# A change to a kernel

A Trainium2 kernel in raw Bass. Each change is traced through the code before it is run; then its result is given, and at the end why.

## The inputs

From the reference program:

~~~python
D_MODEL = 1024
BATCH = 1
SEQ = 512
DEPTH = 2
HEAD_DIM = 64
D_FF = 4 * D_MODEL
RMS_EPS = 1e-6
RWKV_HEADS = 8
RWKV_WIDTH = RWKV_HEADS * HEAD_DIM
RWKV_DECAY_LORA = 64
RWKV_A_LORA = 64
RWKV_GATE_LORA = 128
RWKV_GN_EPS = 6.4e-4
RWKV_SIZES = (RWKV_WIDTH, RWKV_WIDTH, RWKV_WIDTH, RWKV_DECAY_LORA, RWKV_A_LORA, RWKV_GATE_LORA)
RWKV_COLS = sum(RWKV_SIZES)
GDN_HEADS = 8
GDN_WIDTH = GDN_HEADS * HEAD_DIM
GDN_CONV = 4
GDN_CHUNK = 64
GDN_SIZES = (3 * GDN_WIDTH, GDN_HEADS, GDN_HEADS, GDN_WIDTH)
GDN_COLS = sum(GDN_SIZES)
EVEN_COLS = RWKV_COLS + GDN_COLS
EVEN_MIX_WIDTH = RWKV_WIDTH + GDN_WIDTH
DSA_HEADS = 8
DSA_KV_HEADS = 2
DSA_GROUP = DSA_HEADS // DSA_KV_HEADS
DSA_WIDTH = DSA_HEADS * HEAD_DIM
IDX_HEADS = 8
IDX_DIM = 64
DSA_TOPK_MAX = 256
DSA_Q_BLOCK = 128
MOBA_HEADS = 8
MOBA_WIDTH = MOBA_HEADS * HEAD_DIM
MOBA_BLOCK = 256
MOBA_TOPK = 3
MOBA_Q_BLOCK = 32
ODD_COLS = sum(ODD_SIZES)
ODD_MIX_WIDTH = DSA_WIDTH + MOBA_WIDTH
~~~

The reference program's inputs, by name, type and shape:

~~~text
x: float32 [1, 512, 1024]
norm1_g: float32 [2, 1024]
norm2_g: float32 [2, 1024]
mlp_w1: float32 [2, 1024, 4096]
mlp_w2: float32 [2, 4096, 1024]
ev_w_in: float32 [1, 1024, 3856]
ev_w_out: float32 [1, 1024, 1024]
rwkv_mu: float32 [1, 1792]
rwkv_w0: float32 [1, 512]
rwkv_w2: float32 [1, 64, 512]
rwkv_a0: float32 [1, 512]
rwkv_a2: float32 [1, 64, 512]
rwkv_g2: float32 [1, 128, 512]
rwkv_k_k: float32 [1, 512]
rwkv_k_a: float32 [1, 512]
rwkv_r_k: float32 [1, 8, 64]
rwkv_lnx_w: float32 [1, 512]
rwkv_lnx_b: float32 [1, 512]
gdn_conv_w: float32 [1, 4, 1536]
gdn_a_log: float32 [1, 8]
gdn_dt_bias: float32 [1, 8]
gdn_norm_w: float32 [1, 64]
od_w_in: float32 [1, 1024, 2888]
od_w_out: float32 [1, 1024, 1024]
dsa_q_norm: float32 [1, 64]
dsa_k_norm: float32 [1, 64]
idx_k_ln_w: float32 [1, 64]
idx_k_ln_b: float32 [1, 64]
moba_q_norm: float32 [1, 64]
moba_k_norm: float32 [1, 64]
~~~

## The kernel

This version passes the check below. Parts that the changes do not touch are left out, as marked.

~~~python
from contextlib import ExitStack, contextmanager
import numpy as np
import concourse.bass as bass
from concourse import mybir
F32 = mybir.dt.float32
F32R = mybir.dt.float32r
I32 = mybir.dt.int32
ALU = mybir.AluOpType
ACT = mybir.ActivationFunctionType
AX = mybir.AxisListType
P = 128
SEQ = 512
D = 1024
DFF = 4096
HD = 64
KT = D // P
TT = SEQ // P
W = SEQ
NH = 8
PAIRS = NH // 2
# ... lines 21 to 25 left out
USLOT = UW + NH
# ... lines 27 to 42 left out
        self.eng, self.sem, self.n, self.loops = eng, sem, 0, []
# ... lines 44 to 64 left out
def trunk_kernel(nc, a, out):
    ctx = ExitStack()
    with ctx:
        def sem(name):
            return ctx.enter_context(nc.semaphore(name))
        ARENA, PARTS = 53000, 28224
        X_HI, PW_HI, X_LO = 6696, 12968, 46704
        with nc.sbuf_tensor("below_x_hi", [P, X_HI], F32), nc.sbuf_tensor("x_hi", [P, KT, W], F32R) as PH, \
                nc.sbuf_tensor("below_pw", [P, PW_HI - X_HI - KT * W], F32), \
                nc.sbuf_tensor("pw_hi", [P, 3, KT, P], F32R) as PWH, nc.sbuf_tensor("pw_lo", [P, 3, KT, P], F32R) as PWL:
            pass
        lower = ctx.enter_context(nc.sbuf_tensor("lower", [P, PARTS], F32))
        with nc.sbuf_tensor("below_x_lo", [P, X_LO - PARTS], F32), nc.sbuf_tensor("x_lo", [P, KT, W], F32R) as PL:
# ... lines 78 to 82 left out
        AH, AL, HL, HH = (parts(n_, 1, KT, W)[:, 0] for n_ in ("a_hi", "a_lo", "h_lo", "h_hi"))
        WH, WL = parts("w_hi", 2, KT, USLOT), parts("w_lo", 2, KT, USLOT)
        ps = ctx.enter_context(nc.psum_tensor("ps", [P, 8, 512], F32))
        bank = [ps[:, i, :] for i in range(8)]
# ... lines 87 to 101 left out
        XT = grid(carve(KT * W), KT, W)
        o_const = carve(4 * P)
        CONST = flat(o_const, 4 * P)
        IDENT, ONES, HEADS2, INCL = (flat(o_const + i * P, P) for i in range(4))
# ... lines 106 to 123 left out
        BETA, GLOG, GTMP, GCUM = by_chunk(NH), by_chunk(NH), by_chunk(NH), by_chunk(NH)
# ... lines 125 to 149 left out
        XIN = grid(o_gqkv, TT, D)
        PR, PR2 = flat(o_z, P), flat(o_z + P, P)
        SQ = [None] + [grid(o_ring + 4 * W, KT, W)] * 3
# ... lines 153 to 158 left out
        JUNK, DIAG, ABF = flat(o_g, D), flat(o_bon, W), flat(o_gqkv + 8 * W, W)
        SQ_KK, SQ_GQ = [SQ_KKS[:, c * W:(c + 1) * W] for c in range(4)], [Z[:, c, :] for c in range(4)]
        SQ_GK = [WA, GD, G2, LW2]
        HALVES = (slice(0, HD), slice(HD, P))
# ... lines 163 to 214 left out
        RSW = [flat(o_score + 4 * W + i * P, P) for i in range(3)]
        assert o_score + 4 * W + 3 * P <= PARTS
        OUTT = grid(work, TT, D)
# ... lines 218 to 227 left out
        bank_filled, bank_read = sem("bank_filled"), sem("bank_read")
# ... lines 229 to 247 left out
        q_out, q_m1, q_m2 = [71, 214], [80, 223], [88, 231]
# ... lines 249 to 253 left out
        q_fin = 287
        VIW = P + NH
        u_out, u_mlp = [0, 48], [4, 52]
        u_ikv, u_iq, u_kv, u_dq, u_mq, u_mk, u_mv = 36, 37, 39, 40, 42, 44, [46, 47]
        (dma_gain, dma_par, dma_late, dma_out, ident, consts, squares, rms, h_ready, topk_rounds,
         pads_zero, lora_shifted, lora_act, conv_out, conv_used, kk_ready, sq_grp, rs_grp, bonus_in, gate_in, gate_ln,
         glog_ready, gcum_ready, l0_dve, l0_act, mix_ready, h1_ready, h_hi, h_lo, mix_hi, mix_lo, hi_ready,
         lo_ready, h1_sq, h1_hi, sq_sum, p_filled, pw_hi, pw_lo, p_hi, p_lo, token_sq, diag_ready) = (sem(n) for n in (
             "dma_gain dma_par dma_late dma_out ident consts squares rms h_ready topk_rounds "
# ... lines 263 to 269 stand in the diff
        (f_grow, f_kt, f_vr, f_vg, f_btok, f_ktok, f_kk, f_bd, f_kd, f_mkv, f_ks, f_u, f_y,
         f_qs, f_sr, f_sg, f_or, f_og, f_tr, f_tg) = (sem(n) for n in (
             "f_grow f_kt f_vr f_vg f_btok f_ktok f_kk f_bd f_kd f_mkv f_ks f_u f_y "
             "f_qs f_sr f_sg f_or f_og f_tr f_tg").split())
        (e_diff, e_dn, e_up, e_ra, e_kb, e_gtri, e_dsub, e_dt, r_kt, r_vr, r_vg, r_btok, r_ktok,
         r_kk, r_lt, r_rbm, r_kd, r_mkv, r_x1, r_ks, r_u, r_y, r_rs, e_state, e_og, e_oc,
         e_sqg, e_sqr, e_var, e_ln, e_rstd, e_on, r_tr, r_tg) = (sem(n) for n in (
             "e_diff e_dn e_up e_ra e_kb e_gtri e_dsub e_dt r_kt r_vr r_vg r_btok r_ktok "
             "r_kk r_lt r_rbm r_kd r_mkv r_x1 r_ks r_u r_y r_rs e_state e_og e_oc "
             "e_sqg e_sqr e_var e_ln e_rstd e_on r_tr r_tg").split())
        (inv_m, inv_q0, inv_x, inv_xm, inv_y, inv_t, inv_q, inv_done) = (sem(n) for n in (
# ... lines 281 to 290 stand in the diff
        VALUES, SUMS = 7, 6
        def slope(b, p):
            return float(np.float32(2.0) ** np.float32(-0.5 * (2 * (b % PAIRS * 2 + p) + b // PAIRS + 1)))
        MIXED = (4, 5, 6, 7, 0, 1, 2, 3)
        LAST_OR, SPARE = 2, (2, 0)
        def sums_to(n):
            return (0, 0, KT - 1, 2 * KT - 4, 3 * KT - 5)[n]
        def rows_of(n):
            return n % TT, slice((n % TT) * P, (n % TT + 1) * P), P * (n % TT + 1)
# ... lines 300 to 307 left out
        x_rows = a["x"][0].rearrange("(t p) d -> p t d", p=P)
# ... lines 309 to 311 left out
        def _(sp):
            def rows(dst, vec):
                sp.dma_start(dst, vec).then_inc(dma_par, 16)
            def parameters():
# ... lines 316 to 327 left out
                for dst, vec in ((ALOG, a["gdn_a_log"].broadcast_to([P, NH])),
                                 (DTB, a["gdn_dt_bias"].broadcast_to([P, NH])),
                                 (LW2[0:HD, :], a["rwkv_w2"][0]), (LW2[HD:P, :], a["rwkv_a2"][0]),
                                 (G2, a["rwkv_g2"][0])):
                    sp.dma_start(dst, vec).then_inc(dma_late, 16)
            for u, (_, _, col, w) in enumerate(tiles):
                if u >= 2:
# ... lines 335 to 341 stand in the diff
                if u >= 2:
                    sp.wait_ge(lo_ready, dyn + (u - 1))
            def load_raw(u, cols, at=0):
                sp.dma_start(RAW[:, u % 2, :, at:at + cols.shape[-1]], kmaj(cols))\
                  .then_inc(raw_full[u % 2], 16)
            def w_out(l):
# ... lines 348 to 351 left out
            def mlp(l):
                w1, w2 = a["mlp_w1"][l], a["mlp_w2"][l].rearrange("(r p) n -> p r n", p=P)
                with sp.Fori(0, 4) as i:
                    for v in range(8):
                        u = u_mlp[l] + v
# ... lines 357 to 359 left out
                        else:
                            sp.dma_start(RAW[:, u % 2, :, 0:UW], w2[:, bass.ds(i * 8, 8), (v - 4) * UW:(v - 3) * UW])\
                              .then_inc(raw_full[u % 2], 16)
            sp.wait_ge(inv_done, 2 * TT)
            sp.wait_ge(f_mkv, TT)
# ... lines 365 to 367 left out
            for half in range(2):
                load_raw(u_ikv, od[:, OD_IK:OD_IK + HD], at=half * HD)
# ... lines 370 to 377 left out
            for g in range(2):
                for half in range(2):
                    load_raw(u_kv, od[:, OD_K + g * HD:OD_K + (g + 1) * HD], at=(2 * g + half) * HD)
            for u0, col in ((u_dq, 0), (u_mq, OD_MQ), (u_mk, OD_MQ + 512)):
                for v in range(2):
                    columns(u0 + v, col + v * UW)
            for v in range(2):
                columns(u_mv[v], OD_MV + v * UW)
# ... lines 386 to 394 stand in the diff
                if q >= 8:
                    pe.wait_ge(bank_read, dyn + (q - 7))
                return bank[q % 8]
            def keep_busy(o, n):
                for _ in range(n):
                    pe.matmul(o, ONES, CONST, start=True, stop=True)
            def norm(n):
                o = take(q_norm[n])
                pe.wait_ge(sq_sum, sums_to(n + 1))
                pe.matmul(o[:, :], ONES, SQ[n][:, 0, :], start=True, stop=False)
                for k in range(KT - 2, KT):
                    pe.wait_ge(squares, KT * (n - 1) + k + 1)
                    mm = pe.matmul(o[:, :], ONES, SQ[n][:, k, :], start=False, stop=(k == KT - 1))
                mm.then_inc(bank_filled, 1)
            def products(o, pairs, waits=None):
                n_ = len(pairs)
                for i_, (k, wh, wl, xh, xl) in enumerate(pairs):
                    if waits is not None:
                        waits[0](k)
                    pe.matmul(o, wh, xh, start=(i_ == 0), stop=False)
                    pe.matmul(o, wl, xh, start=False, stop=False)
                for i_, (k, wh, wl, xh, xl) in enumerate(pairs):
                    if waits is not None:
                        waits[1](k)
                    mm = pe.matmul(o, wh, xl, start=False, stop=(i_ == n_ - 1))
                return mm
            def bank_of(q):
                if q >= 8:
                    pe.wait_ge(p_read[readers[q - 8]], p_reads(q - 8))
                return bank[q % 8]
            def tile(u):
# ... lines 426 to 428 left out
                products(o[0:w, :], [(k, PWH[:, u % 3, k, 0:w], PWL[:, u % 3, k, 0:w], PH[:, k, :], PL[:, k, :])
                                     for k in range(KT)]).then_inc(p_filled, 1)
            def first_tiles():
# ... lines 432 to 438 left out
                for u in range(2):
                    for k in range(KT):
                        pe.wait_ge(p_read[0], p_reads(pq["x"] + k))
                        mm = pe.matmul(o[u], PWH[:, u, k, :], PL[:, k, :], start=False, stop=(k == KT - 1))
                    mm.then_inc(p_filled, 1)
            def head_sums0(name, squared):
                for c in range(4):
                    pe.matmul(bank_of(pq[name] + c), HEADS2, squared[c], start=True, stop=True).then_inc(p_filled, 1)
            pe.wait_ge(ident, 1)
# ... lines 448 to 455 stand in the diff
                mm.then_inc(p_filled, 1)
            first_tiles()
            o = bank_of(pq["norm"])
            pe.wait_ge(diag_ready, 1)
            for i in range(TT):
                mm = pe.matmul(o[:, i * P:(i + 1) * P], ONES, DIAG[:, i * P:(i + 1) * P], start=True, stop=True)
            mm.then_inc(p_filled, 1)
            o = bank_of(pq["par1"])
            pe.wait_ge(dma_par, 16 * (N_PAR - 2))
            pe.transpose(o[:, 0:NPC], PR[0:NPC, :], IDENT[0:NPC, 0:NPC])
            pe.transpose(o[:, P:P + 7], PR2[0:7, :], IDENT[0:7, 0:7]).then_inc(p_filled, 1)
# ... lines 467 to 469 left out
            pe.wait_ge(p_read[0], p_reads(pq["ab"]))
            for i in range(TT):
                mm = pe.transpose(o[:, 16 * i:16 * i + 16], ABF[0:16, i * P:(i + 1) * P], IDENT[0:16, 0:16])
            mm.then_inc(p_filled, 1)
# ... lines 474 to 491 left out
            for part in HALVES:
                for i, rows in enumerate(HALVES):
                    mm = pe.matmul(o[part, 64 + 32 * i:96 + 32 * i], HEADS2[:, rows], wide(GLOG),
                                   start=True, stop=True)
            mm.then_inc(p_filled, 1)
# ... lines 497 to 515 left out
            pe.wait_ge(p_read[0], p_reads(pq["Z"]))
            def turn(b, src, done):
                for j in range(PAIRS):
                    mm = pe.transpose(bank[b][:, j * P:(j + 1) * P], src[:, j, :], IDENT)
                mm.then_inc(done, 1)
            def toks(s, k):
                return slice(s * P + k * HD, s * P + (k + 1) * HD)
            def head_products(s, b, lhs, span, done):
                two = span.rearrange("p (a n) -> p a n", a=2)
                for j in range(PAIRS):
                    for k, first in ((0, 0), (1, 0), (0, 1), (1, 1)):
# ... lines 527 to 529 left out
                        mm = pe.matmul(ps[HALVES[k], b + p, j * P:(j + 1) * P].rearrange("p (a t) -> p a t", a=2),
                                       lhs[part, j, toks(s, k)], two[part, :, at:at + HD], start=True, stop=True)
                mm.then_inc(done, 1)
            def both_halves(b, mats, vals, start):
                for h_ in range(NH):
                    j, q = h_ // 2, h_ % 2
                    for part in HALVES:
                        mm = pe.matmul(ps[part, b, h_ * HD:(h_ + 1) * HD], mats[part, j, q, :], vals[part, j, q, :],
                                       start=(start and h_ == 0), stop=True, skip_group_check=True)
                return mm
            def one_half(k, b, mats, vals):
                part = HALVES[k]
                for h_ in range(NH):
                    j, q = h_ // 2, h_ % 2
                    mm = pe.matmul(ps[part, b, h_ * HD:(h_ + 1) * HD], mats[part, j, q, :], vals[part, j, q, :],
                                   start=True, stop=True)
                return mm
            def by_state(s, k, col, lhs, state, b=4):
                for j in range(PAIRS):
                    for p in range(2):
                        mm = pe.matmul(ps[HALVES[k], b + p, col + j * HD:col + (j + 1) * HD],
                                       lhs[HALVES[p], j, toks(s, k)], state[HALVES[p], j, :], start=True, stop=True)
                return mm
# ... lines 553 to 619 left out
            def state_sums(s, k, reads_above=True):
# ... lines 621 to 623 left out
                def outer(b, lhs, rhs, start):
                    for j in range(PAIRS):
                        for p in range(2):
                            mm = pe.matmul(ps[HALVES[p], b, j * HD:(j + 1) * HD], lhs[part, j, p, :],
                                           rhs[part, j, p, :], start=(start and j == 0), stop=True,
                                           skip_group_check=True)
                    return mm
# ... lines 631 to 635 left out
            def half_added(k, b, mats, vals):
                part = HALVES[k]
                for h_ in range(NH):
                    j, q = h_ // 2, h_ % 2
                    mm = pe.matmul(ps[part, b, h_ * HD:(h_ + 1) * HD], mats[part, j, q, :], vals[part, j, q, :],
                                   start=False, stop=True, skip_group_check=True)
                return mm
# ... lines 643 to 720 left out
            pe.wait_ge(bank_read, Q0)
            pe.sem_inc(bank_filled, Q0)
            def split_unit(u, q, xh, xl, dyn_u=0, dyn_q=0, waits=None, ks=tuple(range(KT))):
                pe.wait_ge(lo_ready, dyn_u + (u + 1))
                for b in range(2):
                    cols = slice(b * P, (b + 1) * P)
                    products(take(q + b, dyn_q)[:, :],
                             [(k, WH[:, u % 2, k, cols], WL[:, u % 2, k, cols], xh[:, k, :], xl[:, k, :])
                              for k in ks], waits if b == 0 else None).then_inc(bank_filled, 1)
# ... lines 730 to 735 stand in the diff
                        split_unit(u_mlp[l] + v, q_m1[l] + 2 * v, AH, AL, i * 8, i * 16)
                    hidden = (lambda k: pe.wait_ge(h1_hi, i * 8 + (32 * l + k + 1)),
                              lambda k: pe.wait_ge(h1_ready, i * 8 + (32 * l + 4 + k + 1)))
                    for v in range(4):
                        split_unit(u_mlp[l] + 4 + v, q_m2[l] + 2 * v, HH, HL, i * 8, i * 16,
                                   hidden if v == 0 else None)
                n, u = 2 * l + 1, u_mlp[l]
                pe.wait_ge(lo_ready, u + 1)
                sums, tile0, tile1 = take(q_norm[n]), take(q_m1[l]), take(q_m1[l] + 1)
                for k in range(KT):
                    pe.wait_ge(h_hi, KT * (n - 1) + k + 1)
                    for b, o in enumerate((tile0, tile1)):
                        cols = slice(b * P, (b + 1) * P)
                        pe.matmul(o[:, :], WH[:, u % 2, k, cols], AH[:, k, :], start=(k == 0), stop=False)
                        pe.matmul(o[:, :], WL[:, u % 2, k, cols], AH[:, k, :], start=False, stop=False)
                pe.wait_ge(sq_sum, sums_to(n + 1))
                pe.matmul(sums[:, :], ONES, SQ[n][:, 0, :], start=True, stop=True).then_inc(bank_filled, 1)
                for b, o in enumerate((tile0, tile1)):
                    cols = slice(b * P, (b + 1) * P)
                    for k in range(KT):
                        pe.wait_ge(h_lo, KT * (n - 1) + k + 1)
                        mm = pe.matmul(o[:, :], WH[:, u % 2, k, cols], AL[:, k, :], start=False,
# ... lines 758 to 765 stand in the diff
                mlp(l)
            projected(0, HH, HL, (lambda k: pe.wait_ge(mix_hi, MIXED.index(k) + 1),
                                  lambda k: pe.wait_ge(mix_lo, MIXED.index(k) + 1)), MIXED)
            norm(2)
            keep_busy(take(q_norm[2] + 1)[:, :], 5)
            u = u_ikv
            pe.wait_ge(lo_ready, u + 1)
            products(take(q_ik)[:, :], [(k, WH[:, u % 2, k, 0:P], WL[:, u % 2, k, 0:P], HH[:, k, :],
                                         HL[:, k, :]) for k in range(KT)], normed_split(2)).then_inc(bank_filled, 1)
            def token_major(o, i, wh, wl):
                rows = slice(i * P, (i + 1) * P)
                return products(o, [(k, HH[:, k, rows], HL[:, k, rows], wh[:, k, :], wl[:, k, :])
                                    for k in range(KT)])
            for v in range(2):
                o = take(q_v + v)
                for i in range(2):
                    mm = token_major(o[:, i * VIW:(i + 1) * VIW], 2 * v + i, WH[:, u % 2, :, P:USLOT],
                                     WL[:, u % 2, :, P:USLOT])
                mm.then_inc(bank_filled, 1)
            def unit_tile(u, b, q):
                cols = slice(b * P, (b + 1) * P)
                pe.wait_ge(lo_ready, u + 1)
                products(take(q)[:, :], [(k, WH[:, u % 2, k, cols], WL[:, u % 2, k, cols], HH[:, k, :], HL[:, k, :])
                                         for k in range(KT)]).then_inc(bank_filled, 1)
            def mv(v):
                u = u_mv[v]
                pe.wait_ge(lo_ready, u + 1)
                for i in range(TT):
                    token_major(take(q_mv[v * TT + i])[:, 0:UW], i, WH[:, u % 2, :, 0:UW],
                                WL[:, u % 2, :, 0:UW])\
                        .then_inc(bank_filled, 1)
            def index_products(i):
                for hh in range(NH):
                    p, j = hh % 2, hh // 2
                    pe.matmul(take(q_idx[(i - 1) * NH + hh])[:, 0:P * (i + 1)],
                              L1[p * HD:(p + 1) * HD, 16 + j, i * P:(i + 1) * P],
                              L1[p * HD:(p + 1) * HD, 20, 0:P * (i + 1)],
                              start=True, stop=True).then_inc(bank_filled, 1)
            pe.wait_ge(bank_read, q_ik + 1)
            pe.matmul(take(q_ikm)[:, :], HEADS2, L1[:, 20, :], start=True, stop=True).then_inc(bank_filled, 1)
            split_unit(u_iq, q_iq[0], HH, HL)
            pe.wait_ge(n_sq, 1)
            pe.matmul(take(q_ikv)[:, :], HEADS2, SQ1[0][:, 0, :], start=True, stop=True).then_inc(bank_filled, 1)
            split_unit(u_iq + 1, q_iq[2], HH, HL)
            pe.wait_ge(n_used, 1)
            pe.wait_ge(bank_read, q_iq[3] + 1)
# ... lines 812 to 815 left out
            def head_sums(n, q, x):
                pe.wait_ge(n_sq, n)
                for t in range(x.shape[1]):
                    pe.matmul(take(q + t)[:, :], HEADS2, x[:, t, :], start=True, stop=True)\
                        .then_inc(bank_filled, 1)
            for v in range(2):
                split_unit(u_dq + v, q_dq[2 * v], HH, HL)
            head_sums(2, q_k2n, SQK)
            split_unit(u_mq, q_mq[0], HH, HL)
            head_sums(3, q_dqn, SQ1[0])
            split_unit(u_mq + 1, q_mq[2], HH, HL)
            split_unit(u_mk, q_mk[0], HH, HL)
            head_sums(4, q_mqn, SQ1[1])
            split_unit(u_mk + 1, q_mk[2], HH, HL)
# ... lines 830 to 833 left out
            pe.wait_ge(bank_read, q_out[1])
            def scores(n):
                i, rows, wdt = rows_of(n)
                b = n // TT
                for p in range(2):
                    if n >= 2:
                        pe.wait_ge(at_z, 2 * (n - 2) + p + 1)
                    part = slice(p * HD, (p + 1) * HD)
                    pe.matmul(bank[n % 2 * 2 + p][:, 0:wdt], L1[part, b, rows], L1[part, 8 + b, 0:wdt],
                              start=True, stop=True).then_inc(at_qk, 1)
            def turned(n):
                i, rows, wdt = rows_of(n)
                for p in range(2):
                    pe.wait_ge(at_p, 2 * n + p + 1)
                    if n >= 1:
                        pe.wait_ge(at_pt[p], n)
                    for s in range(i + 1):
                        mm = pe.transpose(bank[4 + p][:, s * P:(s + 1) * P],
                                          ZB[n % NZ][:, p, s * P:(s + 1) * P], IDENT)
                    mm.then_inc(at_t, 1)
            def values(b):
                if b >= 1:
                    pe.wait_ge(at_pv, b)
                for p in range(2):
                    pe.wait_ge(at_pt[p], TT * (b + 1))
                for s in range(TT):
                    for p in range(2):
                        mm = pe.matmul(bank[VALUES][p * HD:(p + 1) * HD, s * P:W],
# ... lines 862 to 864 left out
                mm.then_inc(at_o, 1)
            def row_sums(n):
                i, rows, _ = rows_of(n)
                pe.wait_ge(at_rw, n + 1)
                if i == 0 and n >= TT:
                    pe.wait_ge(at_rb, n // TT)
                mm = pe.transpose(bank[SUMS][:, rows], RSW[n % 3], IDENT)
                mm.then_inc(at_rs, 1)
# ... lines 873 to 880 left out
                    if n > LAG:
                        row_sums(n - LAG - 1)
                    if n - LAG >= TT and (n - LAG) % TT == 0:
                        values((n - LAG) // TT - 1)
            row_sums(STEPS - 1)
            values(2 * PAIRS - 1)
# ... lines 887 to 900 stand in the diff
            def filled(q, dyn=0):
                act.wait_ge(bank_filled, dyn + (q + 1))
            def src(q):
                return bank[q % 8]
# ... lines 905 to 911 stand in the diff
                    act.activation(SQ[n][:, k, :], XT[:, k, :], ACT.Square).then_inc(squares, 1)
                    if n % 2 == 1:
                        act.activation(AH[:, k, :], XT[:, k, :], ACT.Copy,
                                       scale=pc("norm2", n // 2 * KT + k)).then_inc(h_hi, 1)
                    between(k)
                filled(q_norm[n])
                act.wait_ge(bank_read, q_norm[n])
                act.activation(RS[n], src(q_norm[n])[:, :], ACT.Ln, bias=RMS_EPS, scale=1.0 / D)\
                   .then_inc(bank_read, 1)
                act.wait_ge(bank_read, q_norm[n] + 1)
                act.activation(RS[n], RS[n], ACT.Exp, scale=-0.5).then_inc(rms, 1)
            def weight_hi(u, dyn=0, q_done=None, dyn_q=0):
                act.wait_ge(raw_full[u % 2], dyn + raw_count(u))
                if q_done is not None:
                    filled(q_done, dyn_q)
                w = unit_cols(u)
                act.activation(WH[:, u % 2, :, 0:w], RAW[:, u % 2, :, 0:w], ACT.Copy).then_inc(hi_ready, 1)
            def h_split(n):
                for k in range(KT):
                    act.wait_ge(h_ready, k + 1)
                    act.activation(HH[:, k, :], SQ[n][:, k, :], ACT.Copy).then_inc(h_hi, 1)
            def tile_hi(u):
# ... lines 934 to 937 left out
                act.activation(PWH[:, u % 3, :, 0:w], PRAW[:, u % 2, :, 0:w], ACT.Copy).then_inc(pw_hi, 1)
            def inverse_norm(name, squared):
                q = pq[name]
                for c in range(4):
                    act.wait_ge(p_filled, q + c + 1)
                    act.activation(squared[c], bank[(q + c) % 8], ACT.Ln, bias=1e-6).then_inc(p_read[1], 1)
                act.wait_ge(p_read[1], p_reads(q + 3))
# ... lines 945 to 951 left out
            def silu0(i):
                act.wait_ge(p_read[0], p_reads(tile_q[15 + i]))
                act.activation(GQKV[:, i, :], GQKV[:, i, :], ACT.Silu).then_inc(conv_used, 1)
            tile_hi(0)
            act.wait_ge(p_read[0], p_reads(pq["par0"]))
            for k in range(KT):
                act.wait_ge(p_filled, pq["x"] + k + 1)
                act.activation(PH[:, k, :], bank[(pq["x"] + k) % 8], ACT.Copy, scale=pc("norm1", k)).then_inc(p_hi, 1)
                if k == 3:
                    tile_hi(1)
            for i in range(TT):
                act.activation(JUNK, XIN[:, i, :], ACT.Square, accum_out=SSQ[:, i:i + 1]).then_inc(token_sq, 1)
# ... lines 964 to 967 left out
            act.activation(RS[0], bank[q % 8], ACT.Ln, bias=RMS_EPS, scale=1.0 / D).then_inc(p_read[1], 1)
            act.wait_ge(p_read[1], p_reads(q))
# ... lines 970 to 972 left out
            for x in range(len(tiles)):
                if x + 3 < len(tiles):
                    tile_hi(x + 3)
                if x == 1:
                    act.wait_ge(p_read[0], p_reads(pq["lora0"]))
                    act.activation(WA[0:HD, :], WA[0:HD, :], ACT.Tanh).then_inc(lora_act, 1)
                if x == 2:
                    act.wait_ge(p_read[0], p_reads(pq["lora1"]))
# ... lines 981 to 987 left out
                if x == 6:
                    for c in range(4):
                        for i, (dst, bias) in enumerate(((BON, "w0"), (B, "a0"))):
                            q = pq["wa"] + 2 * c + i
                            act.wait_ge(p_filled, q + 1)
                            act.activation(dst[:, c, :], bank[q % 8], ACT.Sigmoid, bias=pc(bias, c))\
                               .then_inc(p_read[1], 1)
                if x == 7:
                    for c in range(4):
                        q = pq["g"] + c
                        act.wait_ge(p_filled, q + 1)
                        act.activation(G[:, c, :], bank[q % 8], ACT.Copy).then_inc(p_read[1], 1)
# ... lines 1000 to 1002 left out
                if x == 15:
# ... lines 1004 to 1010 left out
                    last.then_inc(p_read[1], 1)
# ... lines 1012 to 1041 left out
            def token_rows(s):
# ... lines 1043 to 1045 left out
                act.activation(flat4(VR[s % 2]), bank[0], ACT.Copy).then_inc(r_vr, 1)
                act.wait_ge(f_vg, s + 1)
                act.activation(flat4(VG[s % 2]), bank[1], ACT.Copy).then_inc(r_vg, 1)
# ... lines 1049 to 1051 left out
                act.activation(flat4(BTOK[s % 2]), bank[2], ACT.Copy).then_inc(r_btok, 1)
                act.wait_ge(f_ktok, s + 1)
                act.activation(flat4(KTOK[s % 2]), bank[3], ACT.Copy).then_inc(r_ktok, 1)
# ... lines 1055 to 1157 left out
            def mlp(l):
                def quarter(i, units):
                    for v in range(8):
                        if v < 4:
                            for b in (2 * v, 2 * v + 1):
                                sq = SQT[:, b % 4, :]
                                act.wait_ge(bank_read, i * 16 + (q_m1[l] + b + 1))
                                act.activation(sq, sq, ACT.Square).then_inc(h1_sq, 1)
                                act.wait_ge(h1_sq, i * 8 + (32 * l + b + 1))
                                act.activation(HH[:, b, :], sq, ACT.Copy).then_inc(h1_hi, 1)
                        if v < units:
                            weight_hi(u_mlp[l] + 2 + v, i * 64, q_m1[l] + 2 * v + 1, i * 16)
                with act.Fori(0, 3) as i:
                    quarter(i, 8)
                quarter(3, 6)
            for k in MIXED:
                act.wait_ge(mix_ready, 2 * TT - 1 if k >= 4 else 2 * TT)
                act.activation(HH[:, k, :], (R if k < 4 else GQ)[:, k % 4, :], ACT.Copy).then_inc(mix_hi, 1)
# ... lines 1176 to 1183 left out
            def evacuate(q, tile):
                filled(q)
                act.activation(L1[:, tile, :], src(q)[:, :], ACT.Copy).then_inc(bank_read, 1)
            evacuate(q_ik, 20)
            for v in range(2):
                filled(q_v + v)
                for i in range(2):
                    vin = src(q_v + v)[:, i * VIW:i * VIW + P].rearrange("p (g d) -> p g d", g=2)
                    act.activation(VALL[:, 2 * v + i, 0:512].rearrange("p (g r d) -> p g r d", g=2, r=4),
                                   vin.unsqueeze(2).broadcast_to([P, 2, 4, HD]), ACT.Copy)
                act.activation(IW[:, 2 * v:2 * v + 2, :],
                               src(q_v + v)[:, 0:2 * VIW].rearrange("p (i c) -> p i c", i=2)[:, :, P:VIW],
                               ACT.Copy, scale=float(NH) ** -0.5).then_inc(bank_read, 1)
# ... lines 1197 to 1199 left out
            act.wait_ge(bank_read, q_ikm + 1)
# ... lines 1201 to 1203 left out
            def mv(v):
                for i in range(TT):
                    q = q_mv[v * TT + i]
                    filled(q)
                    act.activation(VALL[:, i, 512 + v * UW:512 + (v + 1) * UW],
                                   src(q)[:, 0:UW], ACT.Copy).then_inc(bank_read, 1)
            def inverse_rms(q, x):
                for c in range(x.shape[1]):
                    filled(q + c)
                    act.activation(x[:, c, :], src(q + c)[:, :], ACT.Ln, bias=RMS_EPS,
                                   scale=1.0 / HD).then_inc(bank_read, 1)
                act.wait_ge(bank_read, q + x.shape[1])
# ... lines 1216 to 1221 left out
            for i in range(1, TT):
                for hh in range(NH):
                    filled(q_idx[u])
                    if u >= 4:
                        act.wait_ge(idx_acc, u - 3)
                    act.activation(RT[:, u % 4, 0:P * (i + 1)], src(q_idx[u])[:, 0:P * (i + 1)],
                                   ACT.Relu, scale=float(HD) ** -0.5).then_inc(bank_read, 1)
# ... lines 1229 to 1232 left out
            act.wait_ge(bank_read, q_k[1] + 1)
# ... lines 1234 to 1238 left out
            def squares_of(x, q_last, sq):
                act.wait_ge(bank_read, q_last + 1)
# ... lines 1241 to 1259 left out
            def probs(n):
                i, rows, wdt = rows_of(n)
                if n >= 8:
                    act.wait_ge(at_ri, n - 7)
                for p in range(2):
                    col = n % 8 * 2 + p
                    act.wait_ge(at_z, 2 * n + p + 1)
                    z = ZB[n % NZ][:, p, 0:wdt]
                    act.activation(z, z, ACT.Exp, bias=NMX[:, col:col + 1], scale=-1.0,
                                   accum_out=RSUM[:, col:col + 1]).then_inc(at_p, 1)
            def out_turned(n):
                i, rows, wdt = rows_of(n)
                b = n // TT
                act.wait_ge(at_t, 2 * n + 1)
                if i == 0 and b >= 2:
                    act.wait_ge(at_o, b - 1)
                act.activation(PT[b % 2][0][:, 0:i + 1, rows],
                               bank[4][:, 0:wdt].rearrange("p (s t) -> p s t", t=P),
                               ACT.Copy).then_inc(at_pt[0], 1)
            def sums_out(b):
                act.wait_ge(at_rs, TT * (b + 1))
                if b >= 1:
                    act.wait_ge(at_pv, b)
                act.activation(RB, bank[SUMS][:, :], ACT.Copy).then_inc(at_rb, 1)
            def mixed(b):
                act.wait_ge(at_pv, b + 1)
                act.activation(HH[:, b, :], PV[b % 2], ACT.Copy).then_inc(mix_hi, 1)
# ... lines 1287 to 1291 left out
                    if m > TT and m % TT == 1:
                        sums_out(m // TT - 1)
                    if m > TT and m % TT == 3:
                        mixed(m // TT - 1)
                    out_turned(m)
            sums_out(2 * PAIRS - 1)
            mixed(2 * PAIRS - 1)
# ... lines 1299 to 1308 stand in the diff
            mul, add, sub = ALU.mult, ALU.add, ALU.subtract
            def filled(q, dyn=0):
                dve.wait_ge(bank_filled, dyn + (q + 1))
            def src(q):
                return bank[q % 8]
            dve.sem_inc(h1_ready, 4)
# ... lines 1315 to 1317 left out
            def read0(ins, q):
                ins.then_inc(p_read[0], 1)
                dve.wait_ge(p_read[0], p_reads(q))
            read0(dve.tensor_copy(PC[:, 0:32], filled0(pq["par0"])[:, 0:32]), pq["par0"])
            for k in range(KT):
                o = bank[(pq["x"] + k) % 8]
                dve.wait_ge(p_hi, k + 1)
                dve.tensor_copy(XT[:, k, :], o)
                dve.scalar_tensor_tensor(out=PL[:, k, :], in0=o, scalar=pc("norm1", k), in1=as_f32(PH[:, k, :]),
                                         op0=mul, op1=sub).then_inc(p_read[0], 1)
            dve.wait_ge(token_sq, TT)
            for i in range(TT):
                ins = dve.tensor_scalar(DIAG[:, i * P:(i + 1) * P], IDENT, SSQ[:, i:i + 1], None, mul)
# ... lines 1331 to 1345 left out
            def convolved(name, c, i):
# ... lines 1347 to 1355 left out
                ins.then_inc(p_read[0], 1)
# ... lines 1357 to 1362 left out
            for c, dst in enumerate((WA, GD)):
                _, ins = shifted(dst, "lora%d" % c, 0, 12 + c)
                ins.then_inc(p_read[0], 1)
# ... lines 1366 to 1378 left out
            for i, col in enumerate((DQN, MQN)):
                half = slice(i * PAIRS, (i + 1) * PAIRS)
                dve.tensor_scalar(QW[:, half], QSCALE[:, half], pc2(col), None, mul)
# ... lines 1382 to 1389 left out
            for c in range(4):
                cum = CUM[:, c, :, :].rearrange("p k t -> p (k t)")
                dve.wait_ge(p_read[1], p_reads(pq["wa"] + 2 * c))
# ... lines 1393 to 1398 left out
            dve.wait_ge(p_read[1], p_reads(pq["wa"] + 7))
# ... lines 1400 to 1423 left out
            for c in range(4):
                q = pq["bon"] + c
                dve.tensor_tensor(BON[:, c, :], filled0(q), V[:, c, :], mul).then_inc(p_read[0], 1)
# ... lines 1427 to 1442 left out
            def gated_inputs():
# ... lines 1444 to 1446 left out
                dve.wait_ge(p_read[1], sum(readers))
                dve.sem_inc(bank_read, Q0)
# ... lines 1449 to 1676 left out
            def mlp(l):
                dve.wait_ge(rms, 2 * l + 2)
                def relu(i, b):
                    q = q_m1[l] + b
                    filled(q, i * 16)
                    dve.wait_ge(h1_ready, i * 8 + (32 * l + b + 1))
                    dve.scalar_tensor_tensor(out=SQT[:, b % 4, :], in0=src(q)[:, :], scalar=0.0, in1=RS[2 * l + 1],
                                             op0=ALU.max, op1=mul).then_inc(bank_read, 1)
                def hidden_lo(i, b):
                    dve.wait_ge(h1_hi, i * 8 + (32 * l + b + 1))
                    dve.tensor_tensor(HL[:, b, :], SQT[:, b % 4, :], as_f32(HH[:, b, :]), sub).then_inc(h1_ready, 1)
# ... lines 1688 to 1693 left out
                def add_out(i, k):
                    filled(q_m2[l] + k, i * 16)
                    dve.tensor_tensor(XT[:, k, :], XT[:, k, :], src(q_m2[l] + k)[:, :], add)\
                       .then_inc(bank_read, 1)
                with dve.Fori(0, 3) as i:
# ... lines 1699 to 1710 left out
            filled(q_ikm)
            dve.wait_ge(bank_read, q_ikm)
            dve.scalar_tensor_tensor(out=IK, in0=src(q_ikm)[:, :], scalar=-1.0 / HD, in1=IK,
                                     op0=mul, op1=add).then_inc(ik_centred, 1)
            dve.wait_ge(ik_centred, 1)
            dve.sem_inc(bank_read, 1)
# ... lines 1717 to 1721 left out
            for i in range(1, TT):
                for hh in range(NH):
                    wdt = P * (i + 1)
                    dve.wait_ge(bank_read, q_idx[u] + 1)
# ... lines 1726 to 1737 left out
            with dve.Fori(0, rounds) as r:
# ... lines 1739 to 1774 left out
            def score(n, p):
                i, rows, wdt = rows_of(n)
                b, col = n // TT, n % 8 * 2 + p
                dve.wait_ge(at_qk, 2 * n + p + 1)
                if n >= NZ:
                    dve.wait_ge(at_t, 2 * (n - NZ) + p + 1)
                if n >= 8:
                    dve.wait_ge(at_p, 2 * (n - 8) + p + 1)
                dve.tensor_tensor_reduce(out=ZB[n % NZ][:, p, 0:wdt],
                                         in0=BIAS[:, b // PAIRS, bias_off(i):bias_off(i) + wdt],
                                         in1=bank[n % 2 * 2 + p][:, 0:wdt], scale=slope(b, p), scalar=3.0e38,
                                         op0=add, op1=ALU.min, accum_out=NMX[:, col:col + 1]).then_inc(at_z, 1)
            def out_turned(n):
                i, rows, wdt = rows_of(n)
                b = n // TT
                dve.wait_ge(at_t, 2 * n + 2)
                if i == 0 and b >= 2:
                    dve.wait_ge(at_o, b - 1)
                dve.tensor_copy(PT[b % 2][1][:, 0:i + 1, rows],
                                bank[5][:, 0:wdt].rearrange("p (s t) -> p s t", t=P)).then_inc(at_pt[1], 1)
            def inverse(n):
                cols = slice(n % 8 * 2, n % 8 * 2 + 2)
                dve.wait_ge(at_p, 2 * n + 2)
                if n >= 8:
                    dve.wait_ge(at_rw, n - 7)
                dve.reciprocal(RINV[:, cols], RSUM[:, cols]).then_inc(at_ri, 1)
            def scaled_values(b):
                dve.wait_ge(at_rb, b + 1)
                dve.wait_ge(at_o, b + 1)
                if b >= 2:
                    dve.wait_ge(mix_lo, KT + b - 1)
                dve.tensor_tensor(PV[b % 2], bank[VALUES][:, :], RB, mul).then_inc(at_pv, 1)
# ... lines 1807 to 1811 left out
                    inverse(n - 1)
                m = n - LAG
                if m >= 0:
                    if m > TT and m % TT == 2:
                        scaled_values(m // TT - 1)
                    out_turned(m)
# ... lines 1818 to 1823 stand in the diff
            mul = ALU.mult
            FULL = grid(o_kk, LEVELS, P)
            def select(x, base, pattern, cm, fill, op=ALU.is_ge):
                t.link(pool.affine_select(out=x, in_=x, pattern=pattern, compare_op=op, fill=fill,
                                          base=base, channel_multiplier=cm))
            t.step(pool.memset(IDENT, 0.0))
# ... lines 1830 to 1835 left out
            pool.affine_select(out=IDENT, in_=IDENT, pattern=[[-1, P]], compare_op=ALU.not_equal, fill=1.0,
# ... lines 1837 to 1871 left out
            for part in HALVES:
                t.link(pool.tensor_copy(MERGE[part], FULL[part, :, part]))
                t.link(pool.tensor_copy(INCLC[part], INCL[part, part]))
                t.link(pool.tensor_copy(EYEC[part], IDENT[part, part]))
# ... lines 1876 to 1894 left out
            for s in range(TT):
# ... lines 1896 to 1904 left out
                else:
                    rows = slice(s * P, (s + 1) * P)
                    for j in range(PAIRS):
                        pool.tensor_scalar(BON[:, j, rows], BON[:, j, rows], pc("lnx_b", j), None, ALU.add)\
                            .then_inc(bon_ready, 1)
                    pool.wait_ge(r_rs, 2 * TT)
                    pool.tensor_tensor(QSS, QSS, EG[:, s, :].rearrange("p (j q) -> p j q", q=2).unsqueeze(3)
                                       .broadcast_to([P, PAIRS, 2, HD]), ALU.mult).then_inc(r_qs, 1)
            def weight_lo(u, dyn=0):
                pool.wait_ge(hi_ready, dyn + (u + 1))
                w = unit_cols(u)
                pool.tensor_tensor(WL[:, u % 2, :, 0:w], RAW[:, u % 2, :, 0:w],
                                   as_f32(WH[:, u % 2, :, 0:w]), ALU.subtract)\
                    .then_inc(lo_ready, 1)
            def weights(first, last):
                with pool.Fori(0, (last - first) // 2) as i:
# ... lines 1921 to 1940 left out
            def wide_sums(n):
                col = n % 8 * 2
                pool.wait_ge(at_ri, n + 1)
                if n >= 3:
                    pool.wait_ge(at_rs, n - 2)
                pool.tensor_copy(RSW[n % 3].rearrange("p (q v) -> p q v", q=2),
                                 RINV[:, col:col + 2].unsqueeze(2).broadcast_to([P, 2, HD])).then_inc(at_rw, 1)
            def mixed_lo(b):
                pool.wait_ge(mix_hi, KT + b + 1)
                pool.tensor_tensor(HL[:, b, :], PV[b % 2], as_f32(HH[:, b, :]), ALU.subtract).then_inc(mix_lo, 1)
# ... lines 1951 to 1957 left out
            weights(u_out[1] + 2, u_mlp[1] + 32)
# ... lines 1959 to 1979 left out
~~~

## The check

Each version is built for the chip and then run in the instruction-level simulator with its race detector on. The run must end, and the outputs must be finite and agree with the reference within bounds. A version can fail by a data race, a semaphore race, a deadlock, NaN or inf, wrong values, a read of memory that it has not written, or a refusal by the build. The simulator fills memory that was never written with NaN and refuses most reads of bytes that still belong to an earlier tile.

## Change 1, to the kernel above

~~~diff
--- before.py
+++ after.py
@@ -263,7 +263,7 @@
              "pads_zero lora_shifted lora_act conv_out conv_used kk_ready sq_grp rs_grp bonus_in gate_in gate_ln "
              "glog_ready gcum_ready l0_dve l0_act mix_ready h1_ready h_hi h_lo mix_hi mix_lo hi_ready "
              "lo_ready h1_sq h1_hi sq_sum p_filled pw_hi pw_lo p_hi p_lo token_sq diag_ready").split())
-        dma_x, p_read = [sem("dma_x0"), sem("dma_x1")], [sem("p_read_dve"), sem("p_read_act")]
+        dma_x, p_read = [sem(f"dma_x{i}") for i in range(4)], [sem("p_read_dve"), sem("p_read_act")]
         pr_full = [sem("pr_full0"), sem("pr_full1")]
         raw_full = [sem("raw_full0"), sem("raw_full1")]
         act_step, dve_step, pool_step = sem("act_step"), sem("dve_step"), sem("pool_step")
@@ -281,10 +281,10 @@
             "inv_m inv_q0 inv_x inv_xm inv_y inv_t inv_q inv_done").split())
         LAST = LEVELS - 1
         (n_sq, n_rs, n_used, ik_centred, dist_ready, idx_acc, idx_masked,
-         r_rss, r_qs, bon_ready, at_qk, at_z, at_p, at_ri, at_t, at_rw, at_rs, at_rb, at_o, at_pv) = (
+         fin_turned, fin_act, fin_dve, r_rss, r_qs, bon_ready, at_qk, at_z, at_p, at_ri, at_t, at_rw, at_rs, at_rb, at_o, at_pv) = (
              sem(n) for n in (
                  "n_sq n_rs n_used ik_centred dist_ready idx_acc idx_masked "
-                 "r_rss r_qs bon_ready at_qk at_z at_p at_ri at_t at_rw at_rs at_rb at_o at_pv").split())
+                 "fin_turned fin_act fin_dve r_rss r_qs bon_ready at_qk at_z at_p at_ri at_t at_rw at_rs at_rb at_o at_pv").split())
         at_pt = [sem("at_pt_act"), sem("at_pt_dve")]
         STEPS = 2 * PAIRS * TT
         LAG = 2
@@ -335,7 +335,9 @@
                     sp.wait_ge(pw_lo, u - 1)
                 sp.dma_start(PRAW[:, u % 2, :, 0:w], kmaj(ev[:, col:col + w])).then_inc(pr_full[u % 2], 16)
                 if u == 0:
-                    sp.dma_start(XIN[:, :, 0:512], x_rows[:, :, 0:512]).then_inc(dma_x[0], 16)
+                    for i in (0, 2):
+                        cols = slice(i * 256, (i + 1) * 256)
+                        sp.dma_start(XIN[:, :, cols], x_rows[:, :, cols]).then_inc(dma_x[i], 16)
                 if u == 1:
                     parameters()
             def unit(u, dyn=0):
@@ -386,9 +388,12 @@
             w_out(1)
             mlp(1)
             for i in range(TT):
-                sp.wait_ge(bank_read, q_fin + 2 * i + 2)
-                sp.dma_start(out[0, i * P:(i + 1) * P, :], OUTT[:, i, :]).then_inc(dma_out, 16)
-            sp.wait_ge(dma_out, 16 * TT)
+                sp.wait_ge(fin_act, i + 1)
+                sp.dma_start(out[0, i * P:(i + 1) * P, 0:512], OUTT[:, i, 0:512]).then_inc(dma_out, 16)
+            for i in (1, 3):
+                sp.wait_ge(fin_dve, i // 2 + 1)
+                sp.dma_start(out[0, i * P:(i + 1) * P, 512:D], OUTT[:, i, 512:D]).then_inc(dma_out, 16)
+            sp.wait_ge(dma_out, 16 * 2 * TT)
         @block.tensor
         def _(pe):
             def take(q, dyn=0):
@@ -448,8 +453,8 @@
             pe.wait_ge(dma_gain, 32)
             pe.transpose(bank_of(pq["par0"])[:, 0:32], PR[0:32, :], IDENT[0:32, 0:32]).then_inc(p_filled, 1)
             for k in range(KT):
-                if k % 4 == 0:
-                    pe.wait_ge(dma_x[k // 4], 16)
+                if k % 2 == 0:
+                    pe.wait_ge(dma_x[k // 2], 16)
                 o = bank_of(pq["x"] + k)
                 for i in range(TT):
                     mm = pe.transpose(o[:, i * P:(i + 1) * P], XIN[:, i, k * P:(k + 1) * P], IDENT)
@@ -730,6 +735,17 @@
             def normed_split(n):
                 return (lambda k: pe.wait_ge(h_hi, KT * (n - 1) + k + 1),
                         lambda k: pe.wait_ge(h_lo, KT * (n - 1) + k + 1))
+            def turned_tiles(half, tiles_):
+                for b in tiles_:
+                    k = 4 * half + b
+                    pe.wait_ge(bank_read, 48 + q_m2[1] + max(k, 3) + 1)
+                    if half == 1 and b == 0:
+                        pe.wait_ge(fin_act, TT)
+                    for i in range(TT):
+                        mm = pe.transpose(bank[(q_m2[1] + i) % 8][:, b * P:(b + 1) * P],
+                                          XT[:, k, i * P:(i + 1) * P], IDENT)
+                        if b == 3:
+                            mm.then_inc(fin_turned, 1)
             def mlp(l):
                 def quarter(i, first):
                     for v in range(first, 4):
@@ -758,8 +774,27 @@
                                        stop=(k == KT - 1))
                     mm.then_inc(bank_filled, 1)
                 quarter(0, 1)
-                with pe.Fori(1, 4) as i:
+                if l == 0:
+                    with pe.Fori(1, 4) as i:
+                        quarter(i, 0)
+                    return
+                with pe.Fori(1, 3) as i:
                     quarter(i, 0)
+                for v in range(4):
+                    split_unit(u_mlp[l] + v, q_m1[l] + 2 * v, AH, AL, 24, 48)
+                hidden = (lambda k: pe.wait_ge(h1_hi, 24 + (32 * l + k + 1)),
+                          lambda k: pe.wait_ge(h1_ready, 24 + (32 * l + 4 + k + 1)))
+                for v in range(3):
+                    split_unit(u_mlp[l] + 4 + v, q_m2[l] + 2 * v, HH, HL, 24, 48, hidden if v == 0 else None)
+                turned_tiles(0, range(4))
+                u = u_mlp[l] + 7
+                pe.wait_ge(lo_ready, 24 + (u + 1))
+                for b in range(2):
+                    cols = slice(b * P, (b + 1) * P)
+                    products(take(q_m2[l] + 6 + b, 48)[:, :],
+                             [(k, WH[:, u % 2, k, cols], WL[:, u % 2, k, cols], HH[:, k, :], HL[:, k, :])
+                              for k in range(KT)]).then_inc(bank_filled, 1)
+                    turned_tiles(1, range(2) if b == 0 else range(2, 4))
             def projected(l, xh, xl, waits, ks):
                 for v in range(4):
                     split_unit(u_out[l] + v, q_out[l] + 2 * v, xh, xl, waits=waits if v == 0 else None, ks=ks)
@@ -887,14 +922,6 @@
             pe.wait_ge(at_rb, 2 * PAIRS)
             projected(1, HH, HL, (lambda k: pe.wait_ge(mix_hi, KT + k + 1),
                                   lambda k: pe.wait_ge(mix_lo, KT + k + 1)), range(KT))
-            pe.wait_ge(bank_read, q_fin)
-            for i in range(TT):
-                for half_ in range(2):
-                    o = take(q_fin + 2 * i + half_)
-                    for b in range(4):
-                        mm = pe.transpose(o[:, b * P:(b + 1) * P],
-                                          XT[:, half_ * 4 + b, i * P:(i + 1) * P], IDENT)
-                    mm.then_inc(bank_filled, 1)
         @block.scalar
         def _(act):
             t = Tally(act, act_step)
@@ -905,7 +932,9 @@
             for i, name in enumerate(("norm1_g", "norm2_g")):
                 act.dma_start(PR[16 * i:16 * i + 16, :], a[name].rearrange("l (c p) -> (l c) p", p=P))\
                    .then_inc(dma_gain, 16)
-            act.dma_start(XIN[:, :, 512:D], x_rows[:, :, 512:D]).then_inc(dma_x[1], 16)
+            for i in (1, 3):
+                cols = slice(i * 256, (i + 1) * 256)
+                act.dma_start(XIN[:, :, cols], x_rows[:, :, cols]).then_inc(dma_x[i], 16)
             def norm(n, ready, between=lambda k: None):
                 for k in range(KT):
                     act.wait_ge(bank_read, ready + k + 1)
@@ -1299,10 +1328,14 @@
             weight_hi(u_out[1] + 1)
             norm_and_weights(1, 3)
             mlp(1)
-            for i in range(2 * TT):
-                filled(q_fin + i)
-                act.activation(OUTT[:, i // 2, (i % 2) * 512:(i % 2 + 1) * 512],
-                               src(q_fin + i)[:, :], ACT.Copy).then_inc(bank_read, 1)
+            for i in range(TT):
+                act.wait_ge(fin_turned, i + 1)
+                act.activation(OUTT[:, i, 0:512], src(q_m2[1] + i)[:, :], ACT.Copy).then_inc(fin_act, 1)
+            for i in (0, 2):
+                act.wait_ge(fin_turned, TT + i + 1)
+                act.activation(OUTT[:, i, 512:D], src(q_m2[1] + i)[:, :], ACT.Copy).then_inc(fin_act, 1)
+                act.wait_ge(fin_act, TT + i // 2 + 1)
+                act.dma_start(out[0, i * P:(i + 1) * P, 512:D], OUTT[:, i, 512:D]).then_inc(dma_out, 16)
         @block.vector
         def _(dve):
             t = Tally(dve, dve_step)
@@ -1818,6 +1851,9 @@
             scaled_values(2 * PAIRS - 1)
             residual(1)
             mlp(1)
+            for i in (1, 3):
+                dve.wait_ge(fin_turned, TT + i + 1)
+                dve.tensor_copy(OUTT[:, i, 512:D], src(q_m2[1] + i)[:, :]).then_inc(fin_dve, 1)
         @block.gpsimd
         def _(pool):
             t = Tally(pool, pool_step)
~~~

### Trace

1. Hunks in the diff's order.
 - `dma_x`: 2 semaphores become 4.
 - New semaphores `fin_turned fin_act fin_dve`.
 - SP input: one 512-column load of `XIN` becomes chunks 0 and 2 of 256 columns.
 - SP output: full-row stores waiting on `bank_read` become half-row stores waiting on `fin_act` and `fin_dve`; the `dma_out` total changes.
 - PE input: waits per two `k` tiles.
 - PE: new `turned_tiles`, writing banks `(q_m2[1] + i) % 8`.
 - PE `mlp`: the last quarter is unrolled for `l == 1`.
 - PE: the `q_fin` block is removed.
 - ACT input: chunks 1 and 3.
 - ACT tail: six copies and two stores.
 - DVE tail: two copies.

2. Names and semaphore space. The changed line of the tuple and that of the string both begin `fin_turned fin_act fin_dve r_rss`, in the same order. The printed semaphores total about 140 before the change and 145 after, below the 256 on the core, of which some are reserved. No name repeats. Closed.

3. Input chunks. SP loads `i*256` for 0 and 2: columns 0:256 and 512:768. ACT loads 256:512 and 768:1024. PE at k=0 waits `dma_x[0]` and reads columns 0:256 over k=0,1. At k=2 it waits `dma_x[1]` for 256:512, at k=4 `dma_x[2]`, and at k=6 `dma_x[3]` for 768:1024. Each semaphore receives one DMA and is awaited at 16, its full count, so all data has landed. The other printed reader, ACT's `Square` over `XIN[:, i, :]`, follows `act.wait_ge(p_filled, pq["x"] + k + 1)` up to k=7, hence all four PE waits. The new `cols` and `i` collide with no later use in the printed lines. Closed.

4. Numbers of the last quarter. `q_m1[1]`=223 and `q_m2[1]`=231; with 48 added, the first products use q 271..278 and the second 279..286. That ends just below `q_fin`=287. Old `quarter(3, 0)` used `i * 8`=24 and `i * 16`=48, the same values as the constants now written. `Fori(1, 3)` covers trips 1 and 2, and `quarter(0, 1)` trip 0, so no quarter is lost or doubled. Unit 7: `u`=59, waits `lo_ready` 24+60=84, as `split_unit` would; `u % 2`=1. Its takes wait for `bank_read` 278 and 279 and use banks 237%8=5 and 238%8=6. `bank_filled` still rises once per tile, to 287.

5. Banks of `turned_tiles`: 231..234 mod 8 give 7, 0, 1, 2. Output tiles k=0..7 of the last quarter (q 279..286) lie in banks 7,0,1,2,3,4,5,6. For half 0 the wait is 48+231+3+1=283 for every b. Is a bank still unread then? `add_out` for k=0..3 carries increments 280..283 on DVE. `take` needs these in q order, and no other printed engine adds to `bank_read` in this stretch. So at 283 banks 7,0,1,2 have been read and `XT[:, 0..3]` has its final sum. The increment is attached to the instruction that both reads PSUM and writes XT, so it covers both.

6. Half 1: k=4,5,6,7 wait for 284, 285, 286, 287. Each is the completion of `add_out(3, k)`. Before the first write PE waits `fin_act` ≥ 4, i.e. ACT's four half-0 copies out of banks 7,0,1,2. DVE does not read those banks in between; its remaining additions read 3,4,5,6.

7. Does PE wait for work that lies behind it? `turned_tiles(0, range(4))` runs after units v=0..2, so `bank_filled` reaches 285 and `add_out` k=3 needs 283. `turned_tiles(1, range(2))` needs `add_out` 4 and 5, whose fills (284, 285) come from v=2. `range(2, 4)` needs k=6 and k=7, both issued before it. ACT must reach its tail: in `quarter(3, 6)` its last `weight_hi` is v=5, waiting for q 223+11+48=282, i.e. `bank_filled` 283, already met by v=1 of the second products. No cycle appears. The hidden DVE tail is lines 1699 to 1710, left out; its order is constrained by the `bank_read` numbering.

8. `fin_turned` rises only at `b == 3`: 1..4 in half 0 and 5..8 in half 1. The Trainium skill states that matmuls complete in program order, so at the inc for bank i the three earlier blocks of that bank are in. While ACT reads bank 7, PE writes 0, 1, 2 and then 5, so no shared bank. In half 1 ACT waits 5 and 7 and reads banks 7 and 1; DVE waits 6 and 8 and reads banks 0 and 2. No two engines meet in a bank: PE never returns to one after its increment without the `fin_act` wait.

9. Accumulation bits. The transposes for half 0 come after `stop` of q 284 and before the `start` of q 285, which is in bank 5. The half-1 calls sit between finished groups. Banks 5 and 6 hold no transpose, so no open group loses its bits. Transposes take fp32 XT and fp32 IDENT into fp32 PSUM, with at most four 128-column blocks, 2 KiB.

10. Content. Block b of bank i receives `XT[:, 4*half+b, i*P:(i+1)*P]` transposed: tokens of tile i, model columns 128*(4*half+b). ACT writes half 0 to `OUTT[:, i, 0:512]`; ACT (0,2) and DVE (1,3) write half 1 to 512:D. All eight pieces are present.

11. Stores. SP waits `fin_act` 1..4 and stores the left halves, then `fin_dve` 1 and 2 for i=1,3. ACT waits `fin_act` 5 and 6 before its own DMAs for i=0,2, needed because issue alone does not order a DMA after the copy. The DMA count is 4+2+2=8, and 8*16=128 equals `16 * 2 * TT`. Two queues share `dma_out`, which the Trainium skill warns about for partial counts; the only wait is for the total, which every DMA must complete. Closed.

12. `OUTT` is now written earlier, before unit 7 is multiplied. What may still be live at `work`? The SQT and RS[3] reads precede: PE passed all `h1_ready` waits in v=0 of the second products, and `bank_read` 283 lies past every `relu`. HH, HL, WH and WL come from `parts`, apart from plain `OUTT`. XT is also separate, since the old tail read XT while ACT wrote OUTT. One candidate stays: Pool's `weight_lo` of unit 7 reads `RAW[:, 1]`, and PE waits `lo_ready` 84 only after `turned_tiles(0)`. The addresses of `work` and RAW are left out, so an overlap is not shown by any printed line.

13. Weighing. Counts, banks, XT readiness and stores all close. The riskiest new access is PE overwriting banks 7,0,1,2 in half 1 while ACT may be reading them, closed by `pe.wait_ge(fin_act, TT)`. The remaining doubt is the unseen placement of `OUTT` against RAW. The forecast is that the version passes.

Verdict before the run: it passes the check (chance of passing: 86 in 100).

### Result

The version passed the check. It also gave the right result on a Trainium2 chip.

## Why change 1 passed

A near version failed with a data race:

~~~text
PsumBankConflict: PSUM bank conflict (core 0): PE WRITE(ps) and the earlier DVE READ(ps) both use PSUM bank 0, partitions 0-31, and nothing orders them: the earlier instruction is DVE instruction #1034 and engine PE is only synchronized with DVE instructions through #1033.
Prior Instruction I-11667 : DVE TensorTensor wait:S[bank_filled]>=281 out=[dt.float32@lower_set+512:[[28224, 128], [1, 512]]] in=[dt.float32@lower_set+512:[[28224, 128], [1, 512]], dt.float32@ps_set:[[4096, 128], [1, 512]]] op=AluOpType.add  update:S[bank_read]++1
[cut]
~~~

From that version to this one:

~~~diff
--- before.py
+++ after.py
@@ -739,5 +739,5 @@
                 for b in tiles_:
                     k = 4 * half + b
-                    pe.wait_ge(bank_read, 48 + q_m2[1] + k + 1)
+                    pe.wait_ge(bank_read, 48 + q_m2[1] + max(k, 3) + 1)
                     if half == 1 and b == 0:
                         pe.wait_ge(fin_act, TT)
~~~

The easiest place to break is the first pass of `turned_tiles(0, range(4))`. At b=0 it needs only `XT[:, 0]`, yet its inner loop writes banks `(q_m2[1] + i) % 8` = 7, 0, 1, 2, which still hold output tiles q 279 to 282. DVE's `add_out` reads those tiles, bringing `bank_read` to 280, 281, 282 and 283. The wait must cover the banks written as well as the column block read. `max(k, 3)` makes it 48+231+3+1 = 283 for every b of half 0.

The near version waited for 48+231+0+1 = 280, which covers bank 7 alone. Its message names the result: a PE write and a DVE read in bank 0, the DVE TensorTensor waiting for `bank_filled` >= 281 (q 280, k=1), and PE synchronized only through the instruction before it. The rule comes from the message and the Trainium skill: two engines must be ordered wherever they use one PSUM bank and quadrant. In half 1, `pe.wait_ge(fin_act, TT)` orders the overwrite after ACT's four copies, and k of 4 to 7 already exceeds 3.

The trace in hindsight. The forecast was right. Step 5 decided it: 283 for every b, with banks 7, 0, 1, 2 all read by then; the near version's message confirms that same pair. Step 6 closes the second reuse of the banks. Recounted: 140 printed semaphores before, 145 after; q 279 to 286 in banks 7,0,1,2,3,4,5,6; `dma_out` 8*16 = 128. Step 12 rested on left-out lines, the addresses of `work` and `RAW`, as it said; step 7 left the hidden DVE tail open. The pass settles both doubts in the simulator, and the chip gave the right result. The final ranking named half 1 as riskiest, while the near failure lies in half 0, which step 5 had closed.

To carry over. When a loop begins reusing PSUM banks while another engine still drains them, check that its first wait covers the last reader of every bank written in that pass, not only the producer of the operand being read.
